# A change to a kernel

A Trainium2 kernel in raw Bass. Each change is traced through the code before it is run; then its result is given, and at the end why.

## The inputs

From the reference program:

~~~python
D_MODEL = 1024
BATCH = 1
SEQ = 256
DEPTH = 1
N_MIXERS = 4
EPS = 1e-6
CONV_WIDTH = 31
HGRN_EXPAND = 128
HGRN_HEADS = D_MODEL // HGRN_EXPAND
HGRN_CHUNK = 64
POOL_WINDOWS = (2, 4, 8, 16)
POOL_GROUPS = len(POOL_WINDOWS)
POOL_DIM = D_MODEL // POOL_GROUPS
SB_HEADS = 16
SB_HEAD_DIM = D_MODEL // SB_HEADS
SB_BLOCK = 128
MOE_GROUPS = 4
MOE_EXPERTS_PER_GROUP = 8
MOE_EXPERTS = MOE_GROUPS * MOE_EXPERTS_PER_GROUP
MOE_TOP_K = 2
MOE_HIDDEN = D_MODEL // 2
MOE_BLOCK = 128
DEPTH_2 = 2
N_A = DEPTH_2 // 2
N_B = DEPTH_2 - N_A
H_A = 16
NOPE_A = 64
ROPE_A = 32
V_A = 64
Q_LORA = 768
KV_LORA = 256
WIDTH_A = H_A * V_A
QBLOCK = 128
H_B = 16
HD_B = 64
WIDTH_B = H_B * HD_B
MOBA_BLOCK = 256
MOBA_TOPK = 3
QCHUNK = 8
THETA = 10000.0
LN_EPS = 1e-5
RMS_EPS = 1e-6
ALPHA = (2 * DEPTH_2) ** 0.25
BETA = (8 * DEPTH_2) ** (-0.25)
_drawn_inputs = setup_inputs
def setup_inputs(seed=0):
    out = dict(first_inputs(seed))
    for name, value in second_inputs(seed + 1).items():
        if name != "x":
            out[name + "_2"] = value
    return out
def setup_inputs(seed=0):
    import zlib
    import numpy as np
    out = dict(_drawn_inputs(seed))
    spreads = {}
    factors = {'ada_b': 3.007,
     'norm_mix_g': 5.403,
     'conv_b_in': 8.0,
     'conv_b_dw': 7.356,
     'conv_ln_g': 4.909,
     'conv_ln_b': 6.692,
     'moe_b_rg': 8.0,
     'moe_b_re': 8.0,
     'mla_q_norm_2': 8.0,
     'mla_kv_norm_2': 8.0}
    for name, (base, spread) in spreads.items():
        noise = np.random.default_rng([zlib.crc32(name.encode()), seed]).standard_normal(out[name].shape)
        drawn = base * np.exp(spread * noise) if base else spread * noise
        out[name] = __import__('jax').numpy.asarray(drawn.astype(out[name].dtype))
    for name, factor in factors.items():
        out[name] = (out[name] * factor).astype(out[name].dtype)
    return out
~~~

## The kernel

This version passes the check below. Parts that the changes do not touch are left out, as marked.

~~~python
from contextlib import ExitStack
import numpy as np
import concourse.bass as bass
from concourse import mybir
ALU = mybir.AluOpType
ACT = mybir.ActivationFunctionType
F32 = mybir.dt.float32
I32 = mybir.dt.int32
AX = mybir.AxisListType
P = 128
T = 256
NT = T // P
D = 1024
KD = D // P
TAPS = 31
EXPERTS = 32
GROUPS = 4
PER_GROUP = EXPERTS // GROUPS
HIDDEN = 512
KF = HIDDEN // P
SLOTS_A = 2 * T
WIN = 64
PADDED = SLOTS_A + WIN
NOWHERE = SLOTS_A
BIG = 1e30
EPS = 1e-6
LN_EPS = 1e-5
ALPHA = 4 ** 0.25
HEADS = 16
NOPE, ROPE = 64, 32
QK = NOPE + ROPE
HD = 64
KQ = 768 // P
KKV = 256 // P
SCALE_A = QK ** -0.5
SCALE_B = HD ** -0.5
SLOT = 4096
RING = 9
RING_C = 7
BODY = 3
LOOPS = EXPERTS // BODY
PEELED = EXPERTS - LOOPS * BODY
PE_TAPS = 13
DIAGS = 8
C_IDENT, C_ONES = 0, P
R_STRICT, R_IOTA = 0, P
R_IOTA32 = R_IOTA
R_IOTA2 = P + SLOTS_A
R_COLS = 2 * P + SLOTS_A
A_MASK, A_COS, A_SIN = 0, T, 2 * T
A_COLS = 3 * T
B_COS, B_SIN, B_ROT = 0, T, 2 * T
B_COLS = 2 * T + P
LOT0 = [("ada_b", 48), ("conv_b_in", 16), ("norm_mix_g", 8), ("norm_ffn_g", 8), ("final_g", 8),
        ("conv_b_dw", 8), ("conv_ln_g", 8), ("conv_ln_b", 8), ("c", 8)]
LOT1 = [("mla_q_norm_2", 6), ("mla_kv_norm_2", 2), ("ln_g_2", 16), ("ln_b_2", 16)]
COL = {}
_at = 0
for _name, _n in LOT0 + LOT1:
    COL[_name] = _at
    _at += _n
LOT0_ROWS = sum(n for _, n in LOT0)
LOT1_ROWS = sum(n for _, n in LOT1)
COL["dw"] = _at
PAR = _at + TAPS * KD
DW_ROWS = TAPS * KD // 2
def two_blocks(nc, A, out):
    with ExitStack() as ctx:
        def sb(name, shape, dt=F32):
            return ctx.enter_context(nc.sbuf_tensor(name, shape, dt))
        sems = {}
        def sem(name):
            if name not in sems:
                sems[name] = ctx.enter_context(nc.semaphore(name))
            return sems[name]
        R0 = RING * SLOT
        R = R0 + KD * T
        arena = sb("arena", [P, R + 13312])
        consts = sb("consts", [P, 2 * P])
        par = sb("par", [P, PAR])
        mod = sb("mod", [P, 48])
        der = sb("der", [P, 40])
        brow = sb("brow", [1, GROUPS + EXPERTS])
        table = sb("table", [1, 4 * EXPERTS + 4], I32)
        ps = [ctx.enter_context(nc.psum_tensor(f"bank{i}", [P, 512], F32)) for i in range(8)]
        def area(off, k, n):
            return arena[:, off:off + k * n].rearrange("p (k n) -> p k n", k=k)
        ident = consts[:, C_IDENT:C_IDENT + P]
        ones = consts[:, C_ONES:C_ONES + P]
        def col(name, j=0):
            return par[:, COL[name] + j:COL[name] + j + 1]
        a1, a2 = der[:, 8:16], der[:, 16:24]
# ... lines 93 to 101 left out
        diag = area(R + 11504, DIAGS, P)
# ... lines 103 to 143 left out
        out_tok = area(R, NT, D)
        final = area(R + 6144, KD, T)
        def slot(s, k=KD, n=512):
            return arena[:, s * SLOT:s * SLOT + k * n].rearrange("p (k n) -> p k n", k=k)
        use, fills, reads = {}, [0] * 8, [0] * 8
        def plan(name, b, readers=1, counted=1):
            use[name] = (b, fills[b], reads[b], reads[b] + readers)
            fills[b] += counted
            reads[b] += readers
        for j in range(KD):
            plan(("x", j), j % 4)
        plan("par", 4)
        plan("ms1", 7)
        plan(("ada", 0), 6)
        plan(("mod", 0), 5)
        for j in range(KD):
            plan(("glu_a", j), 2 * (j % 2))
            plan(("glu_g", j), 2 * (j % 2) + 1)
        for j in range(KD):
            plan(("conv", j), [4, 5, 0, 1][j % 4], counted=0)
        for g in (1, 2):
            plan(("ada", g), 6)
            plan(("mod", g), 3)
        plan("mean1", 2, readers=0)
        plan("var1", 7)
        for j in range(KD):
            plan(("proj1", j), j % 4)
        plan("ms2", 7)
        plan("logit", 5)
        for t in range(NT):
            for half in range(2):
                plan(("h2tok", t, half), 2 * t + half)
        plan("rank", 4, 1)
        for j in range(KD):
            plan(("gather", j), j % 4)
        BEFORE_EXPERTS = list(reads)
        for n in range(4):
            plan(("acc", n), 4 + n, readers=2, counted=0)
        plan("ms3", 7)
        for j in range(KQ + KKV):
            plan(("cq", j), j % 4)
        plan("msq", 7)
# ... lines 186 to 196 left out
        for layer in (0, 1):
            if layer:
                for n in range(2):
# ... lines 200 to 203 left out
                    plan(("rot", n, KD - 1), 4 + (KD - 1) % 2)
                    for w in range(KD if n else 4):
                        plan(("gate2", w) if n else ("v2", w // 2, w % 2), w % 4)
            for i in range(HEADS + 3):
# ... lines 208 to 217 left out
        for t in range(NT):
            for half in range(2):
                plan(("out", t, half), 2 * t + half)
        def may_fill(pe, name):
            b, _, before, _ = use[name]
            if before:
                pe.wait_ge(sem(f"bank{b}_read"), before)
            return ps[b]
        def filled(eng, name):
            b, n, _, _ = use[name]
            eng.wait_ge(sem(f"bank{b}_full"), n + 1)
            return ps[b]
        def full(name):
            return sem(f"bank{use[name][0]}_full")
        def read(name):
            return sem(f"bank{use[name][0]}_read")
        def moved(eng, name):
            b, _, _, after = use[name]
            eng.wait_ge(sem(f"bank{b}_read"), after)
        def cols(w, lo, n, k=KD):
            return w[:, lo:lo + n].rearrange("(k p) n -> p k n", p=P)
        chunks = []
        def chunk(name, s, parts, last):
            chunks.append((name, s, parts, last))
# ... lines 242 to 255 left out
        CHUNKS_A = len(chunks)
        assert CHUNKS_A % RING == 0
        def next_c():
            return (RING_C - 1 + len(chunks) - CHUNKS_A) % RING_C
# ... lines 260 to 274 left out
        for kind, w in (("kv", A["moba_w_kv_2"]), ("in", A["moba_w_in_2"][0])):
            for n in range(4):
                s = next_c()
                if n < 2:
                    last = ("raw", int(kind == "in"), 4 * n + 3)
                else:
                    last = ("v2", 1, n - 2) if kind == "kv" else ("gate2", 4 * n - 5)
                chunk((kind, n), s, [(slot(s), cols(w, 512 * n, 512))], last)
        for n in range(2):
# ... lines 284 to 286 left out
        for i, (name, s, parts, _) in enumerate(chunks):
            if i == CHUNKS_A:
                EXPERT_BASE = list(count)
                for e in range(EXPERTS):
                    for m in range(3):
                        count[3 * (e % BODY) + m] += 16
            count[s] += 16 * len(parts)
            landed[name], place[name] = count[s], s
        def arrived(eng, name):
            eng.wait_ge(sem(f"slot{place[name]}"), landed[name])
            return place[name]
        gu_full, silu_done, hid_ready = sem("gate_up_full"), sem("silu_done"), sem("hidden_ready")
        t_full, t_moved = sem("turned_full"), sem("turned_moved")
        y_full, y_moved, win_ready = sem("down_full"), sem("down_moved"), sem("window_ready")
        GU_BANK, Y_BANK, T_BANK = ps[0], ps[1], ps[2]
        ACC = ps[4:8]
        C_T = BODY
        expert_w = [A["moe_w_gate"][0], A["moe_w_up"][0], A["moe_w_down"][0]]
        def overflow(eng):
            eng.wait_ge(sem("table_ready"), 1)
            most = eng.value_load(table[0:1, EXPERTS:EXPERTS + 1], min_val=0, max_val=T)
            return most > WIN
        S_P1, S_P2, S_W1, S_W2 = 1000, 1002, 1004, 1006
        block = ctx.enter_context(nc.Block())
        @block.sync
        def _(sp):
            sp.dma_start(x_tok, A["x"][0].rearrange("(t p) n -> p t n", p=P)).then_inc(sem("x_in"), 16)
            def load(i):
                _, s, parts, _ = chunks[i]
                for dst, src in parts:
                    sp.dma_start(dst, src).then_inc(sem(f"slot{s}"), 16)
            for i in range(CHUNKS_A):
                if i >= RING:
                    filled(sp, chunks[i - RING][3])
                load(i)
            def load_matrix(e, b, m):
                s = 3 * b + m
                dst = slot(s) if m < 2 else slot(s, KF, D)
                src = expert_w[m][bass.ds(e, 1)].rearrange("e (k p) n -> p (e k) n", p=P)
                sp.dma_start(dst, src).then_inc(sem(f"slot{s}"), 16)
            for e in range(BODY):
                for m in range(3):
                    filled(sp, chunks[CHUNKS_A - RING + 3 * e + m][3])
                    load_matrix(e, e, m)
            with sp.Fori(0, LOOPS - 1) as it:
                for b in range(BODY):
                    sp.wait_ge(gu_full, it * BODY + (b + 1))
                    load_matrix(it * BODY + (BODY + b), b, 0)
                    load_matrix(it * BODY + (BODY + b), b, 1)
                    sp.wait_ge(y_full, it * BODY + (b + 1))
                    load_matrix(it * BODY + (BODY + b), b, 2)
            for b in range(PEELED):
                e = LOOPS * BODY + b
                sp.wait_ge(gu_full, e - BODY + 1)
                load_matrix(e, b, 0)
                load_matrix(e, b, 1)
                sp.wait_ge(y_full, e - BODY + 1)
                load_matrix(e, b, 2)
            with sp.If(overflow(sp)):
                sp.wait_ge(y_full, EXPERTS)
                with sp.Fori(0, EXPERTS) as e:
                    sp.wait_ge(sem("over_done"), e * 3 + 1)
                    for m in range(3):
                        dst = slot(m) if m < 2 else slot(m, KF, D)
                        sp.dma_start(dst, expert_w[m][bass.ds(e, 1)].rearrange("e (k p) n -> p (e k) n", p=P)) \
                            .then_inc(sem("over_in"), 16)
                sp.wait_ge(sem("over_done"), 3 * EXPERTS + 1)
            for i in range(CHUNKS_A, len(chunks)):
                n = i - CHUNKS_A
                s = chunks[i][1]
                if n >= RING_C:
                    filled(sp, chunks[i - RING_C][3])
                elif s == RING_C - 1:
                    sp.wait_ge(gu_full, LOOPS * BODY)
                elif s < 3 * PEELED:
                    e = LOOPS * BODY + s // 3
                    sp.wait_ge(gu_full if s % 3 < 2 else y_full, e + 1)
                load(i)
            for t in range(NT):
                sp.wait_ge(sem(f"out_ready{t}"), 2)
                sp.dma_start(out[0, t * P:(t + 1) * P, :], out_tok[:, t, :]).then_inc(sem("out_done"), 16)
            sp.wait_ge(sem("out_done"), 16 * NT)
        @block.gpsimd
        def _(pool):
# ... lines 371 to 373 left out
            for j in range(KD):
                for w in range(PE_TAPS):
                    if made >= DIAGS:
                        pool.wait_ge(sem("diag_used"), made - DIAGS + 1)
                    pool.tensor_scalar(diag[:, made % DIAGS, :], ident, col("dw", w * KD + j), 0.0,
                                       ALU.mult, ALU.add).then_inc(sem("diag_ready"), 1)
# ... lines 380 to 386 left out
            pool.wait_ge(sem("table_ready"), 1)
            def window(e, r, b, ready):
                place = e if r == 0 else e + (4 + EXPERTS * r)
                ranks = small[:, P * r:P * (r + 1)].rearrange("p (q e) -> p q e", q=2 * NT)
                pool.tensor_copy(own[:, b, :].unsqueeze(2), ranks[:, :, bass.ds(e, 1)]).then_inc(sem("own_ready"), 1)
                pool.wait_ge(sem("own_ready"), e + 1 if r == 0 else e * 3 + (EXPERTS + r))
                at = pool.value_load(table[0:1, bass.ds(place, 1)], min_val=0, max_val=SLOTS_A)
                pool.tensor_copy(xw[b], xg[:, :, bass.ds(at, WIN)])
                for t in range(NT):
                    ins = pool.tensor_scalar(weighted[b][:, t, :], rc[:, R_IOTA2:R_IOTA2 + P], own[:, b, t:t + 1],
                                             own[:, b, NT + t:NT + t + 1], ALU.is_equal, ALU.mult)
                ins.then_inc(ready, 1)
            with pool.Fori(0, LOOPS) as it:
                for b in range(BODY):
# ... lines 401 to 420 left out
            def scale_probs(n):
                pool.wait_ge(sem("sum_inverse"), n + 1)
                b = n % 4
                pool.tensor_scalar(prob[:, b, 0:P], prob[:, b, 0:P], srec[:, b, 0:1], 0.0, ALU.mult, ALU.add)
                pool.tensor_scalar(prob[:, b, P:3 * P], prob[:, b, P:3 * P], srec[:, b, 1:2], 0.0,
                                   ALU.mult, ALU.add).then_inc(sem("probs_ready"), 1)
# ... lines 427 to 437 left out
        def _(act):
            def rows_of(name):
                a = A[name]
                n = len(a.shape)
                flat = a if n == 1 else a.rearrange("a b -> (a b)")
                return flat.rearrange("(r n) -> r n", n=P)
            act.dma_start(consts[:, :], A["k_base"]).then_inc(sem("consts_in"), 16)
            for lot, names in ((0, LOT0), (1, LOT1)):
                at = 0
                for name, n in names:
                    act.dma_start(rows[at:at + n, lot, :], rows_of(name)).then_inc(sem("rows_in"), 16)
                    at += n
            dwr = A["conv_w_dw"][0].rearrange("w (k n) -> (w k) n", n=P)
            for half in range(2):
                act.dma_start(rows[0:DW_ROWS, 2 + half, :], dwr[half * DW_ROWS:(half + 1) * DW_ROWS, :]) \
                    .then_inc(sem("rows_in"), 16)
            act.dma_start(brow[:, 0:GROUPS], A["moe_b_rg"]).then_inc(sem("router_in"), 16)
            act.dma_start(brow[:, GROUPS:GROUPS + EXPERTS], A["moe_b_re"]).then_inc(sem("router_in"), 16)
            def norm_std(name, n, eps):
                bank = filled(act, name)
                to = std if name in ("ms1", "var1", "ms2") else std2
                act.activation(to, bank[:, 0:T], ACT.Sqrt, bias=eps, scale=1.0 / n).then_inc(read(name), 1)
            for j in range(KD):
                moved(act, ("x", j))
                act.activation(sq[:, j, :], xT[:, j, :], ACT.Square).then_inc(sem("squared0"), 1)
            moved(act, "par")
            act.activation(cact[:, :, :], par[:, COL["c"]:COL["c"] + 8].unsqueeze(2).broadcast_to((P, KD, 32)),
                           ACT.Silu).then_inc(sem("c_ready"), 1)
            act.wait_ge(sem("eps_ready"), 2)
            norm_std("ms1", D, eps6)
            moved(act, ("mod", 0))
            for j in range(KD):
                act.wait_ge(sem("h_scaled"), j + 1)
                act.activation(h[:, j, :], h[:, j, :], ACT.Identity, bias=mod[:, j:j + 1]) \
                    .then_inc(sem("h_ready"), 1)
            for j in range(KD):
                bank = filled(act, ("glu_g", j))
                if j >= 4:
                    moved(act, ("glu_a", j - 4))
                act.activation(sg[:, j % 4, :], bank[:, 0:T], ACT.Sigmoid, bias=col("conv_b_in", KD + j)) \
                    .then_inc(read(("glu_g", j)), 1)
            for j in range(KD):
                act.wait_ge(sem("conv_done"), j + 1)
                bank = ps[use[("conv", j)][0]]
                act.activation(y[:, j, :], bank[:, 0:T], ACT.Identity, bias=col("conv_b_dw", j)) \
                    .then_inc(read(("conv", j)), 1)
            for j in range(KD):
                act.wait_ge(sem("centred1"), j + 1)
                act.activation(sq[:, j, :], y[:, j, :], ACT.Square).then_inc(sem("squared1"), 1)
            norm_std("var1", D, eps6)
            for j in range(KD):
                act.wait_ge(sem("normed1"), j + 1)
                act.activation(h[:, j, :], y[:, j, :], ACT.Silu, bias=col("conv_ln_b", j)) \
                    .then_inc(sem("act_ready"), 1)
            for j in range(KD):
                moved(act, ("proj1", j))
                act.activation(sq[:, j, :], xT[:, j, :], ACT.Square).then_inc(sem("squared2"), 1)
                if j == 0:
                    act.dma_start(rc, A["k_route"]).then_inc(sem("route_in"), 16)
                    act.dma_start(wr[:, :, 0:GROUPS], cols(A["moe_w_rg"][0], 0, GROUPS)) \
                        .then_inc(sem("router_in"), 16)
                    act.dma_start(wr[:, :, GROUPS:36], cols(A["moe_w_re"][0], 0, EXPERTS)) \
                        .then_inc(sem("router_in"), 16)
            norm_std("ms2", D, eps6)
            for j in range(KD):
                act.wait_ge(sem("h2_scaled"), j + 1)
                act.activation(h2[:, j, :], scaled[:, j, :], ACT.Identity, bias=mod[:, 24 + j:25 + j]) \
                    .then_inc(sem("h2_ready"), 1)
            for t in range(NT):
# ... lines 507 to 515 left out
            for j in range(0, KD, 2):
                bank = filled(act, ("gather", j))
                act.activation(xg[:, j, 0:SLOTS_A], bank[:, :], ACT.Copy).then_inc(read(("gather", j)), 1)
            def silu(full_sem, n, done):
                act.wait_ge(full_sem, n)
                act.activation(silu_g, GU_BANK[WIN:2 * WIN, :], ACT.Silu).then_inc(done, 1)
            def move_turned(full_sem, n, b, done):
                act.wait_ge(full_sem, n)
                act.activation(turned_e[b], T_BANK[:, :], ACT.Copy).then_inc(done, 1)
            silu(gu_full, 1, silu_done)
            with act.Fori(0, LOOPS) as it:
# ... lines 527 to 589 left out
            def out_norm(layer):
                for j in range(KD):
                    act.wait_ge(sem("centred2"), KD * layer + j + 1)
                    act.activation(sq2[:, j, :], xT[:, j, :], ACT.Square).then_inc(sem("squared4"), 1)
                norm_std(("var2", layer), D, eps5)
                for j in range(KD):
                    act.wait_ge(sem("normed2"), KD * layer + j + 1)
                    to = final if layer else xT
                    act.activation(to[:, j, :], xT[:, j, :], ACT.Identity, bias=col("ln_b_2", KD * layer + j)) \
                        .then_inc(sem("layer_ready"), 1)
# ... lines 600 to 624 left out
        def _(pe):
# ... lines 626 to 628 left out
            for j in range(KD):
# ... lines 630 to 632 left out
                mm.then_inc(full(("x", j)), 1)
            pe.wait_ge(sem("rows_in"), 16 * (len(LOT0) + len(LOT1) + 2))
            bank = may_fill(pe, "par")
            for lot, n, at in ((0, LOT0_ROWS, 0), (1, LOT1_ROWS, LOT0_ROWS), (2, DW_ROWS, COL["dw"]),
                               (3, DW_ROWS, COL["dw"] + DW_ROWS)):
                mm = pe.transpose(bank[:, at:at + n], rows[0:n, lot, :], ident[0:n, 0:n])
            mm.then_inc(full("par"), 1)
            def total(name, src, tiles, ready):
                bank = may_fill(pe, name)
                for k in range(tiles):
                    ready(k)
                    mm = pe.matmul(bank[:, 0:T], ones, src[:, k, :], start=(k == 0), stop=(k == tiles - 1))
                mm.then_inc(full(name), 1)
            def project(name, w, lo, m, rhs, k0=0, n=T, at=0, part=0, tiles=KD, done=True, ready=None):
                bank = ps[use[name][0]]
                for k in range(tiles):
                    if ready:
                        ready(k)
                    mm = pe.matmul(bank[part:part + m, at:at + n], w[:, k, lo:lo + m], rhs[:, k0 + k, :],
                                   start=(k == 0), stop=(k == tiles - 1))
                if done:
                    mm.then_inc(full(name), 1)
            total("ms1", sq, KD, lambda k: pe.wait_ge(sem("squared0"), k + 1))
            def ada(g):
                pe.wait_ge(sem("c_ready"), 1)
                bank = may_fill(pe, ("ada", g))
                for i in range(4):
                    w = slot(arrived(pe, ("ada", 4 * g + i)))
                    for k in range(KD):
                        for c in range(4):
                            mm = pe.matmul(bank[32 * c:32 * c + 32, i * P:(i + 1) * P], cact[:, k, :],
                                           w[:, k, c * P:(c + 1) * P], start=(k == 0), stop=(k == KD - 1),
                                           skip_group_check=True)
                mm.then_inc(full(("ada", g)), 1)
            def ada_columns(g):
                bank = may_fill(pe, ("mod", g))
                moved(pe, ("ada", g))
                for i in range(4):
                    mm = pe.transpose(bank[:, i * P:(i + 1) * P], ada_rows[:, i * P:(i + 1) * P], ident)
                mm.then_inc(full(("mod", g)), 1)
            ada(0)
            ada_columns(0)
            for n in range(4):
                w = slot(arrived(pe, ("glu", n)))
                for jj in range(2):
                    j = 2 * n + jj
                    may_fill(pe, ("glu_a", j))
                    project(("glu_a", j), w, jj * P, P, h,
                            ready=(lambda k: pe.wait_ge(sem("h_ready"), k + 1)) if j == 0 else None)
                    may_fill(pe, ("glu_g", j))
                    project(("glu_g", j), w, 256 + jj * P, P, h)
            made = 0
            for j in range(KD):
                name = ("conv", j)
                bank = may_fill(pe, name)
                pe.wait_ge(sem("u_edge"), 1)
                moved(pe, ("glu_a", j))
                for w in range(PE_TAPS):
                    pe.wait_ge(sem("diag_ready"), made + 1)
                    mm = pe.matmul(bank[:, 0:T], diag[:, made % DIAGS, :], u[:, j, w:w + T],
                                   start=(w == 0), stop=(w == PE_TAPS - 1))
                    mm.then_inc(sem("diag_used"), 1)
                    made += 1
            for g in (1, 2):
                ada(g)
                ada_columns(g)
            total("mean1", y, KD, lambda k: moved(pe, ("conv", k)))
            total("var1", sq, KD, lambda k: pe.wait_ge(sem("squared1"), k + 1))
            for n in range(2):
                w = slot(arrived(pe, ("proj1", n)))
                for j in range(4 * n, 4 * n + 4):
                    may_fill(pe, ("proj1", j))
                    project(("proj1", j), w, (j % 4) * P, P, h,
                            ready=(lambda k: pe.wait_ge(sem("act_ready"), k + 1)) if j == 0 else None)
            total("ms2", sq, KD, lambda k: pe.wait_ge(sem("squared2"), k + 1))
            pe.wait_ge(sem("router_in"), 64)
            bank = may_fill(pe, "logit")
            for t in range(NT):
                for k in range(KD):
                    pe.wait_ge(sem("h2_ready"), k + 1)
                    pe.matmul(bank[:, t * 64:t * 64 + 36], h2[:, k, t * P:(t + 1) * P], wr[:, k, :],
                              start=(k == 0), stop=False)
                mm = pe.matmul(bank[:, t * 64:t * 64 + 36], ones[0:1, :], brow[0:1, :], start=False, stop=True)
            mm.then_inc(full("logit"), 1)
            for t in range(NT):
                for half in range(2):
                    name = ("h2tok", t, half)
                    bank = may_fill(pe, name)
                    for j in range(4):
                        mm = pe.transpose(bank[:, j * P:(j + 1) * P], h2[:, 4 * half + j, t * P:(t + 1) * P], ident)
                    mm.then_inc(full(name), 1)
            pe.wait_ge(sem("chosen"), 1)
            pe.wait_ge(sem("route_in"), 16)
            bank = may_fill(pe, "rank")
            strict = rc[:, R_STRICT:R_STRICT + P]
            picked = small[:, 384:448].rearrange("p (t e) -> p t e", t=NT)
# ... lines 729 to 733 left out
            for j in range(KD):
                name = ("gather", j)
                bank = may_fill(pe, name)
                for t in range(NT):
                    pe.wait_ge(sem("sel_ready"), t + 1)
# ... lines 739 to 748 left out
            def gate_up(b, wu, wg):
                for k in range(KD):
                    for half, w in ((0, wu), (1, wg)):
                        mm = pe.matmul(GU_BANK[half * WIN:(half + 1) * WIN, :], xw[b][:, k, :], w[:, k, :],
                                       start=(k == 0), stop=(k == KD - 1), skip_group_check=True)
                return mm
            def turn(b):
                for t in range(NT):
                    lo = KF * WIN + t * P
                    pe.transpose(T_BANK[:, lo:lo + P], weighted[b][:, t, :], ident)
                for f in range(KF):
                    mm = pe.transpose(T_BANK[:, f * WIN:(f + 1) * WIN], hid[:, f * P:(f + 1) * P],
                                      ident[0:WIN, 0:WIN])
                return mm
            def down(b, w):
                for f in range(KF):
                    for half in range(2):
                        mm = pe.matmul(Y_BANK[half * WIN:(half + 1) * WIN, :], hid_t[b][:, f, :],
                                       w[:, f, half * 512:(half + 1) * 512], start=(f == 0), stop=(f == KF - 1),
                                       skip_group_check=True)
                return mm
            def combine(b):
                for j in range(4):
                    for half in range(2):
                        rows_ = slice(half * WIN, (half + 1) * WIN)
                        mm = pe.matmul(ACC[2 * half + j // 2][:, (j % 2) * T:(j % 2 + 1) * T],
                                       y_e[rows_, j * P:(j + 1) * P], comb[b][rows_, :],
                                       start=False, stop=False, skip_group_check=True)
                return mm
            def step(e, b, uses, first=0):
# ... lines 779 to 790 left out
                if first != 2:
                    pe.wait_ge(y_moved, e - 1)
                    combine(b2)
                pe.wait_ge(sem(f"slot{3 * b1 + 2}"), (uses or last_uses)(3 * b1 + 2, -1 if b == 0 else 0))
                pe.wait_ge(t_moved, e)
                down(b1, slot(3 * b1 + 2, KF, D)).then_inc(y_full, 1)
            def last_uses(s, back):
                return (LOOPS + 1 + back) * 16 + EXPERT_BASE[s]
# ... lines 799 to 808 left out
            with pe.If(overflow(pe)):
                with pe.Fori(0, EXPERTS) as e:
                    pe.wait_ge(sem("over_in"), e * 48 + 48)
                    for r in range(3):
# ... lines 813 to 820 left out
                        combine(0).then_inc(sem("over_done"), 1)
            total("ms3", sq2, KD, lambda k: pe.wait_ge(sem("squared3"), k + 1))
            for n in range(2):
                w = slot(arrived(pe, ("cq", n)))
                for j in range(4 * n, 4 * n + 4):
                    may_fill(pe, ("cq", j))
                    project(("cq", j), w, (j % 4) * P, P, xT,
                            ready=(lambda k: pe.wait_ge(sem("x_normed"), k + 1)) if j == 0 else None)
            total("msq", sq2, KQ, lambda k: pe.wait_ge(sem("squared5"), k + 1))
            bank = may_fill(pe, "mskv")
            for k in range(KKV):
# ... lines 832 to 858 left out
            for n in range(4):
                w = slot(arrived(pe, ("uq", n)), KQ, 384)
                for p in (2 * n, 2 * n + 1):
                    name = ("q", p)
                    may_fill(pe, name)
                    for half in range(2):
                        project(name, w, ((2 * p + half) % 4) * QK, QK, cq, at=half * T, tiles=KQ, done=half == 1)
            def attention(layer, q_of, k_of, ready):
                for i in range(HEADS + 3):
                    if i < HEADS:
# ... lines 869 to 895 left out
            def out_layer(layer):
                for n in range(2):
                    w = slot(arrived(pe, ("wo", layer, n)))
                    for j in range(4 * n, 4 * n + 4):
                        may_fill(pe, ("proj2", layer, j))
                        project(("proj2", layer, j), w, (j % 4) * P, P, o,
                                ready=(lambda k: moved(pe, ("o", layer, k))) if j == 0 else None)
                total(("mean2", layer), xT, KD, lambda k: moved(pe, ("proj2", layer, k)))
                total(("var2", layer), sq2, KD, lambda k: pe.wait_ge(sem("squared4"), KD * layer + k + 1))
            def ready_a(i):
                if i == 0:
                    pe.wait_ge(sem("krope_spread"), 1)
                    for p in range(HEADS // 2 - 4, HEADS // 2):
                        moved(pe, ("kn", p))
                    pe.wait_ge(sem("mla_in"), 16)
                    for t in range(NT):
                        for n in range(2):
                            moved(pe, ("v1", t, n))
                pe.wait_ge(sem("q_ready"), i // 2 + 1)
            attention(0, lambda i: qh[0:QK, i, :], lambda i: kh[0:QK, i, :], ready_a)
            out_layer(0)
            def rotate(n, j):
                name = ("rot", n, j)
                bank = may_fill(pe, name)
                moved(pe, ("raw", n, j))
                pe.matmul(bank[:, 0:T], bc[:, B_ROT:B_ROT + P], raw_b[:, j, :], start=True, stop=True) \
                    .then_inc(full(name), 1)
            for n, kind in enumerate(("kv", "in")):
                for j in range(KD):
# ... lines 925 to 927 left out
                    project(("raw", n, j), w, (j % 4) * P, P, xT,
                            ready=(lambda k: pe.wait_ge(sem("layer_ready"), k + 1)) if n == j == 0 else None)
                    if j == 1 and n == 0:
                        pe.wait_ge(sem("moba_in"), 16)
# ... lines 932 to 950 left out
            def ready_b(i):
                if i == 0:
                    for t in range(NT):
                        for n in range(2):
                            moved(pe, ("v2", t, n))
                pe.wait_ge(sem("turned"), KD + i // 2 + 1)
            attention(1, lambda i: qb[HD * (i % 2):HD * (i % 2) + HD, i // 2, :],
                      lambda i: kb[HD * (i % 2):HD * (i % 2) + HD, i // 2, :], ready_b)
            out_layer(1)
            for t in range(NT):
                for half in range(2):
                    name = ("out", t, half)
                    bank = may_fill(pe, name)
                    for j in range(4):
                        pe.wait_ge(sem("layer_ready"), KD + 4 * half + j + 1)
# ... lines 966 to 968 left out
        def _(dve):
            steps = [0]
            def then(ins):
                steps[0] += 1
                ins.then_inc(sem("vector_step"), 1)
                dve.wait_ge(sem("vector_step"), steps[0])
            rstd_count = [0]
            def inverse(name, parked):
                moved(dve, name)
                dve.reciprocal(parked, std if name in ("ms1", "var1", "ms2") else std2) \
                    .then_inc(sem("rstd_ready"), 1)
                rstd_count[0] += 1
                dve.wait_ge(sem("rstd_ready"), rstd_count[0])
                return parked
            def rstd_of(name):
                return inverse(name, ps[use[name][0]][:, T:2 * T])
            dve.memset(eps6, EPS).then_inc(sem("eps_ready"), 1)
            dve.memset(eps5, LN_EPS).then_inc(sem("eps_ready"), 1)
            for j in range(KD):
                bank = filled(dve, ("x", j))
                dve.tensor_copy(xT[:, j, :], bank[:, 0:T]).then_inc(read(("x", j)), 1)
            bank = filled(dve, "par")
            dve.tensor_copy(par[:, :], bank[:, 0:PAR]).then_inc(read("par"), 1)
            rstd = rstd_of("ms1")
            dve.memset(u[:, :, 0:TAPS - 1], 0.0).then_inc(sem("u_edge"), 1)
            moved(dve, "par")
            def modulation(g):
                bank = filled(dve, ("ada", g))
                dve.tensor_copy(ada_rows, bank[:, :]).then_inc(read(("ada", g)), 1)
                bank = filled(dve, ("mod", g))
                dve.tensor_tensor(mod[:, 16 * g:16 * g + 16].rearrange("p (i c) -> p i c", i=4),
                                  bank[:, :].rearrange("p (i c n) -> p i c n", i=4, c=4)[:, :, :, 0],
                                  par[:, 16 * g:16 * g + 16].rearrange("p (i c) -> p i c", i=4),
                                  ALU.add).then_inc(read(("mod", g)), 1)
                moved(dve, ("mod", g))
            modulation(0)
            then(dve.scalar_tensor_tensor(out=a1, in0=mod[:, 8:16], scalar=1.0,
                                          in1=par[:, COL["norm_mix_g"]:COL["norm_mix_g"] + 8],
                                          op0=ALU.add, op1=ALU.mult))
            for j in range(KD):
                moved(dve, ("x", j))
                dve.scalar_tensor_tensor(out=h[:, j, :], in0=xT[:, j, :], scalar=a1[:, j:j + 1], in1=rstd,
                                         op0=ALU.mult, op1=ALU.mult).then_inc(sem("h_scaled"), 1)
            for j in range(KD):
                bank = filled(dve, ("glu_a", j))
                moved(dve, ("glu_g", j))
                dve.scalar_tensor_tensor(out=u[:, j, TAPS - 1:], in0=bank[:, 0:T], scalar=col("conv_b_in", j),
                                         in1=sg[:, j % 4, :], op0=ALU.add, op1=ALU.mult) \
                    .then_inc(read(("glu_a", j)), 1)
            dve.wait_ge(sem("u_edge"), 1)
            taps = TAPS - PE_TAPS
            for j in range(0, KD, 2):
                for w in range(taps):
                    for c in range(2):
                        name = ("conv", j + c)
                        bank = ps[use[name][0]]
                        if w == 0:
                            moved(dve, ("glu_a", j + c))
                            dve.wait_ge(sem("diag_used"), PE_TAPS * (j + c + 1))
                        else:
                            dve.wait_ge(sem("tap_done"), (j // 2) * 2 * (taps - 1) + 2 * (w - 1) + c + 1)
                        done = sem("conv_done") if w == taps - 1 else sem("tap_done")
                        dve.scalar_tensor_tensor(out=bank[:, 0:T], in0=u[:, j + c, PE_TAPS + w:PE_TAPS + w + T],
                                                 scalar=col("dw", (PE_TAPS + w) * KD + j + c), in1=bank[:, 0:T],
                                                 op0=ALU.mult, op1=ALU.add).then_inc(done, 1)
            modulation(1)
            modulation(2)
            then(dve.scalar_tensor_tensor(out=a2, in0=mod[:, 32:40], scalar=1.0,
                                          in1=par[:, COL["norm_ffn_g"]:COL["norm_ffn_g"] + 8],
                                          op0=ALU.add, op1=ALU.mult))
            bank = filled(dve, "mean1")
            for j in range(KD):
                moved(dve, ("conv", j))
                dve.scalar_tensor_tensor(out=y[:, j, :], in0=bank[:, 0:T], scalar=-1.0 / D, in1=y[:, j, :],
                                         op0=ALU.mult, op1=ALU.add).then_inc(sem("centred1"), 1)
            dve.wait_ge(sem("centred1"), KD)
            rstd = rstd_of("var1")
            for j in range(KD):
                dve.scalar_tensor_tensor(out=y[:, j, :], in0=y[:, j, :], scalar=col("conv_ln_g", j), in1=rstd,
                                         op0=ALU.mult, op1=ALU.mult).then_inc(sem("normed1"), 1)
            for j in range(KD):
                bank = filled(dve, ("proj1", j))
                dve.scalar_tensor_tensor(out=xT[:, j, :], in0=bank[:, 0:T], scalar=mod[:, 16 + j:17 + j],
                                         in1=xT[:, j, :], op0=ALU.mult, op1=ALU.add) \
                    .then_inc(read(("proj1", j)), 1)
            rstd = rstd_of("ms2")
            for j in range(KD):
                moved(dve, ("proj1", j))
                dve.scalar_tensor_tensor(out=scaled[:, j, :], in0=xT[:, j, :], scalar=a2[:, j:j + 1], in1=rstd,
                                         op0=ALU.mult, op1=ALU.mult).then_inc(sem("h2_scaled"), 1)
            def tmp(at, n, e):
                return small[:, at:at + n * e].rearrange("p (t e) -> p t e", t=n)
            def wide(a, n):
                return a.unsqueeze(2).broadcast_to((P, NT, n))
# ... lines 1063 to 1156 left out
            for j in range(1, KD, 2):
                bank = filled(dve, ("gather", j))
                dve.tensor_copy(xg[:, j, 0:SLOTS_A], bank[:, :]).then_inc(read(("gather", j)), 1)
            def gated(done):
                dve.tensor_tensor(hid, GU_BANK[0:WIN, :], silu_g, ALU.mult).then_inc(done, 1)
            def move_result(done):
                dve.tensor_copy(y_e, Y_BANK[:, :]).then_inc(done, 1)
            dve.wait_ge(silu_done, 1)
            gated(hid_ready)
# ... lines 1166 to 1256 left out
            def merge(layer, p):
                name = ("o", layer, p)
                bank = filled(dve, name)
                dve.tensor_tensor(o[:, p, :], bank[:, 0:T], gate[:, p, :], ALU.mult).then_inc(read(name), 1)
# ... lines 1261 to 1296 left out
_USED = ["x", "c", "ada_w", "ada_b", "norm_mix_g", "norm_ffn_g", "final_g", "conv_w_in", "conv_b_in",
# ... lines 1298 to 1301 left out
def shape_constants():
# ... lines 1303 to 1308 left out
    def tables(dim):
        inv = np.float32(10000.0) ** (-np.arange(0, dim, 2, dtype=np.float32) / np.float32(dim))
        ang = np.arange(T, dtype=np.float32)[None, :] * inv.astype(np.float32)[:, None]
        ang = np.concatenate([ang, ang], 0)
        return np.cos(ang), np.sin(ang)
# ... lines 1314 to 1326 left out
    moba = np.concatenate([np.tile(cos, (2, 1)), np.tile(sin, (2, 1)), rot], 1)
    return {"k_base": base, "k_route": route, "k_mla": mla, "k_moba": moba}
def kernel(**inputs):
# ... lines 1330 to 1336 left out
    for name, a in given.items():
        arrays[f"in_{name}"] = a
        A[name] = nc.dram_tensor(f"in_{name}", a.shape, mybir.dt.from_np(a.dtype), kind="ExternalInput").ap()
    out = nc.dram_tensor("out_0", (1, T, D), F32, kind="ExternalOutput").ap()
# ... lines 1341 to 1344 left out
~~~

## The check

Each version is built for the chip and then run in the instruction-level simulator with its race detector on. The run must end, and the outputs must be finite and agree with the reference within bounds. A version can fail by a data race, a semaphore race, a deadlock, NaN or inf, wrong values, a read of memory that it has not written, or a refusal by the build. The simulator fills memory that was never written with NaN and refuses most reads of bytes that still belong to an earlier tile.

## Change 1, to the kernel above

~~~diff
--- before.py
+++ after.py
@@ -40,7 +40,7 @@
 BODY = 3
 LOOPS = EXPERTS // BODY
 PEELED = EXPERTS - LOOPS * BODY
-PE_TAPS = 13
+PE_TAPS = 6
 DIAGS = 8
 C_IDENT, C_ONES = 0, P
 R_STRICT, R_IOTA = 0, P
@@ -159,12 +159,12 @@
         for j in range(KD):
             plan(("glu_a", j), 2 * (j % 2))
             plan(("glu_g", j), 2 * (j % 2) + 1)
-        for j in range(KD):
-            plan(("conv", j), [4, 5, 0, 1][j % 4], counted=0)
+        for pair in range(KD // 2):
+            plan(("conv", pair), 4 + pair % 2, readers=2, counted=0)
         for g in (1, 2):
             plan(("ada", g), 6)
-            plan(("mod", g), 3)
-        plan("mean1", 2, readers=0)
+            plan(("mod", g), 7)
+        plan("mean1", 6, readers=0)
         plan("var1", 7)
         for j in range(KD):
             plan(("proj1", j), j % 4)
@@ -311,6 +311,7 @@
         @block.sync
         def _(sp):
             sp.dma_start(x_tok, A["x"][0].rearrange("(t p) n -> p t n", p=P)).then_inc(sem("x_in"), 16)
+            sp.wait_ge(sem("rows_in"), 16 * (len(LOT0) + len(LOT1) + 2))
             def load(i):
                 _, s, parts, _ = chunks[i]
                 for dst, src in parts:
@@ -470,17 +471,28 @@
                 act.wait_ge(sem("h_scaled"), j + 1)
                 act.activation(h[:, j, :], h[:, j, :], ACT.Identity, bias=mod[:, j:j + 1]) \
                     .then_inc(sem("h_ready"), 1)
-            for j in range(KD):
+            def sigmoid(j):
                 bank = filled(act, ("glu_g", j))
                 if j >= 4:
                     moved(act, ("glu_a", j - 4))
                 act.activation(sg[:, j % 4, :], bank[:, 0:T], ACT.Sigmoid, bias=col("conv_b_in", KD + j)) \
                     .then_inc(read(("glu_g", j)), 1)
-            for j in range(KD):
-                act.wait_ge(sem("conv_done"), j + 1)
-                bank = ps[use[("conv", j)][0]]
-                act.activation(y[:, j, :], bank[:, 0:T], ACT.Identity, bias=col("conv_b_dw", j)) \
-                    .then_inc(read(("conv", j)), 1)
+            def convolved(pair):
+                act.wait_ge(sem("conv_done"), 2 * pair + 2)
+                bank = ps[use[("conv", pair)][0]]
+                for c in range(2):
+                    j = 2 * pair + c
+                    act.activation(y[:, j, :], bank[:, c * T:(c + 1) * T], ACT.Identity, bias=col("conv_b_dw", j)) \
+                        .then_inc(read(("conv", pair)), 1)
+            for j in range(5):
+                sigmoid(j)
+            convolved(0)
+            sigmoid(5)
+            sigmoid(6)
+            convolved(1)
+            sigmoid(7)
+            convolved(2)
+            convolved(3)
             for j in range(KD):
                 act.wait_ge(sem("centred1"), j + 1)
                 act.activation(sq[:, j, :], y[:, j, :], ACT.Square).then_inc(sem("squared1"), 1)
@@ -672,31 +684,36 @@
                 mm.then_inc(full(("mod", g)), 1)
             ada(0)
             ada_columns(0)
-            for n in range(4):
-                w = slot(arrived(pe, ("glu", n)))
-                for jj in range(2):
-                    j = 2 * n + jj
-                    may_fill(pe, ("glu_a", j))
-                    project(("glu_a", j), w, jj * P, P, h,
-                            ready=(lambda k: pe.wait_ge(sem("h_ready"), k + 1)) if j == 0 else None)
-                    may_fill(pe, ("glu_g", j))
-                    project(("glu_g", j), w, 256 + jj * P, P, h)
-            made = 0
-            for j in range(KD):
-                name = ("conv", j)
-                bank = may_fill(pe, name)
+            def glu(j):
+                w = slot(arrived(pe, ("glu", j // 2)))
+                may_fill(pe, ("glu_a", j))
+                project(("glu_a", j), w, (j % 2) * P, P, h,
+                        ready=(lambda k: pe.wait_ge(sem("h_ready"), k + 1)) if j == 0 else None)
+                may_fill(pe, ("glu_g", j))
+                project(("glu_g", j), w, 256 + (j % 2) * P, P, h)
+            def convolve(j):
+                bank = may_fill(pe, ("conv", j // 2))
                 pe.wait_ge(sem("u_edge"), 1)
                 moved(pe, ("glu_a", j))
                 for w in range(PE_TAPS):
+                    made = j * PE_TAPS + w
                     pe.wait_ge(sem("diag_ready"), made + 1)
-                    mm = pe.matmul(bank[:, 0:T], diag[:, made % DIAGS, :], u[:, j, w:w + T],
-                                   start=(w == 0), stop=(w == PE_TAPS - 1))
+                    mm = pe.matmul(bank[:, (j % 2) * T:(j % 2 + 1) * T], diag[:, made % DIAGS, :],
+                                   u[:, j, w:w + T], start=(w == 0), stop=(w == PE_TAPS - 1))
                     mm.then_inc(sem("diag_used"), 1)
-                    made += 1
-            for g in (1, 2):
-                ada(g)
-                ada_columns(g)
-            total("mean1", y, KD, lambda k: moved(pe, ("conv", k)))
+            glu(0)
+            for j in range(1, KD + 1):
+                if j < KD:
+                    glu(j)
+                if j == KD:
+                    ada(2)
+                convolve(j - 1)
+                if j == 4:
+                    ada(1)
+                if j == 5:
+                    ada_columns(1)
+            ada_columns(2)
+            total("mean1", y, KD, lambda k: moved(pe, ("conv", k // 2)))
             total("var1", sq, KD, lambda k: pe.wait_ge(sem("squared1"), k + 1))
             for n in range(2):
                 w = slot(arrived(pe, ("proj1", n)))
@@ -992,15 +1009,17 @@
             rstd = rstd_of("ms1")
             dve.memset(u[:, :, 0:TAPS - 1], 0.0).then_inc(sem("u_edge"), 1)
             moved(dve, "par")
-            def modulation(g):
+            def ada_row(g):
                 bank = filled(dve, ("ada", g))
                 dve.tensor_copy(ada_rows, bank[:, :]).then_inc(read(("ada", g)), 1)
+            def modulation(g):
                 bank = filled(dve, ("mod", g))
                 dve.tensor_tensor(mod[:, 16 * g:16 * g + 16].rearrange("p (i c) -> p i c", i=4),
                                   bank[:, :].rearrange("p (i c n) -> p i c n", i=4, c=4)[:, :, :, 0],
                                   par[:, 16 * g:16 * g + 16].rearrange("p (i c) -> p i c", i=4),
                                   ALU.add).then_inc(read(("mod", g)), 1)
                 moved(dve, ("mod", g))
+            ada_row(0)
             modulation(0)
             then(dve.scalar_tensor_tensor(out=a1, in0=mod[:, 8:16], scalar=1.0,
                                           in1=par[:, COL["norm_mix_g"]:COL["norm_mix_g"] + 8],
@@ -1009,36 +1028,50 @@
                 moved(dve, ("x", j))
                 dve.scalar_tensor_tensor(out=h[:, j, :], in0=xT[:, j, :], scalar=a1[:, j:j + 1], in1=rstd,
                                          op0=ALU.mult, op1=ALU.mult).then_inc(sem("h_scaled"), 1)
-            for j in range(KD):
+            def merge_glu(j):
                 bank = filled(dve, ("glu_a", j))
                 moved(dve, ("glu_g", j))
                 dve.scalar_tensor_tensor(out=u[:, j, TAPS - 1:], in0=bank[:, 0:T], scalar=col("conv_b_in", j),
                                          in1=sg[:, j % 4, :], op0=ALU.add, op1=ALU.mult) \
                     .then_inc(read(("glu_a", j)), 1)
+            taps = TAPS - PE_TAPS
+            def tap(pair, first_tap, last_tap):
+                bank = ps[use[("conv", pair)][0]]
+                for w in range(first_tap, last_tap):
+                    for c in range(2):
+                        j = 2 * pair + c
+                        if w == 0:
+                            moved(dve, ("glu_a", j))
+                            dve.wait_ge(sem("diag_used"), PE_TAPS * (2 * pair + 2))
+                        else:
+                            dve.wait_ge(sem("tap_done"), pair * 2 * (taps - 1) + 2 * (w - 1) + c + 1)
+                        done = sem("conv_done") if w == taps - 1 else sem("tap_done")
+                        to = bank[:, c * T:(c + 1) * T]
+                        dve.scalar_tensor_tensor(out=to, in0=u[:, j, PE_TAPS + w:PE_TAPS + w + T],
+                                                 scalar=col("dw", (PE_TAPS + w) * KD + j), in1=to,
+                                                 op0=ALU.mult, op1=ALU.add).then_inc(done, 1)
             dve.wait_ge(sem("u_edge"), 1)
-            taps = TAPS - PE_TAPS
-            for j in range(0, KD, 2):
-                for w in range(taps):
-                    for c in range(2):
-                        name = ("conv", j + c)
-                        bank = ps[use[name][0]]
-                        if w == 0:
-                            moved(dve, ("glu_a", j + c))
-                            dve.wait_ge(sem("diag_used"), PE_TAPS * (j + c + 1))
-                        else:
-                            dve.wait_ge(sem("tap_done"), (j // 2) * 2 * (taps - 1) + 2 * (w - 1) + c + 1)
-                        done = sem("conv_done") if w == taps - 1 else sem("tap_done")
-                        dve.scalar_tensor_tensor(out=bank[:, 0:T], in0=u[:, j + c, PE_TAPS + w:PE_TAPS + w + T],
-                                                 scalar=col("dw", (PE_TAPS + w) * KD + j + c), in1=bank[:, 0:T],
-                                                 op0=ALU.mult, op1=ALU.add).then_inc(done, 1)
-            modulation(1)
+            merge_glu(0)
+            merge_glu(1)
+            for pair in range(KD // 2):
+                if pair < KD // 2 - 1:
+                    merge_glu(2 * pair + 2)
+                if pair == 2:
+                    ada_row(1)
+                if pair == 3:
+                    modulation(1)
+                    ada_row(2)
+                tap(pair, 0, taps // 2)
+                if pair < KD // 2 - 1:
+                    merge_glu(2 * pair + 3)
+                tap(pair, taps // 2, taps)
             modulation(2)
             then(dve.scalar_tensor_tensor(out=a2, in0=mod[:, 32:40], scalar=1.0,
                                           in1=par[:, COL["norm_ffn_g"]:COL["norm_ffn_g"] + 8],
                                           op0=ALU.add, op1=ALU.mult))
             bank = filled(dve, "mean1")
             for j in range(KD):
-                moved(dve, ("conv", j))
+                moved(dve, ("conv", j // 2))
                 dve.scalar_tensor_tensor(out=y[:, j, :], in0=bank[:, 0:T], scalar=-1.0 / D, in1=y[:, j, :],
                                          op0=ALU.mult, op1=ALU.add).then_inc(sem("centred1"), 1)
             dve.wait_ge(sem("centred1"), KD)
~~~

### Trace

1. The diff, hunk by hunk.
   - `PE_TAPS` goes from 13 to 6. This sets the diag products per j, `diag_used`, `diag_ready` and the DVE tap count.
   - Plan: conv goes to one bank per pair (4 or 5, two readers, uncounted), mod 1 and 2 to bank 7, mean1 to bank 6.
   - SP: a wait on `rows_in` is added before the weight loads.
   - ACT: sigmoid and convolved are interleaved.
   - PE: `glu(j)` and `convolve(j)` are interleaved, with `ada(1)`, `ada_columns(1)` and `ada(2)` placed between them.
   - DVE: `ada_row` is split from `modulation`, and `merge_glu` and `tap` are interleaved. The mean1 loop uses `("conv", j // 2)`.

2. Read counters of the moved banks.
   - Bank 4: par takes reads 0 to 1, pair 0 takes 1 to 3, pair 2 takes 3 to 5.
   - Bank 5: mod 0 takes 0 to 1, pair 1 takes 1 to 3, pair 3 takes 3 to 5.
   - `convolved(pair)` issues two increments of `read(("conv", pair))`, which matches `readers=2`.
   - Bank 6: ada 0, 1 and 2 end at 1, 2 and 3. mean1 waits for 3 and adds none.
   - Bank 7: ms1 ends at 1, mod 1 at 2, mod 2 at 3, and var1 waits for 3.
   - The counts agree.

3. Does mod 1 in bank 7 overwrite the rstd of ms1, parked in columns T:2T?
   - `ada_columns(1)` writes all 512 columns after waiting, on bank 7, only for bank7_read >= 1, an ACT increment.
   - PE has passed `h_ready` >= 8 in `glu(0)`. That follows `h_scaled` 8, the last DVE read of the parked rstd.
   - The overwrite is therefore ordered.

4. Do the two halves of a conv bank disturb each other?
   - `convolve(0)` writes columns 0:256 and `convolve(1)` writes 256:512 with `start=(w == 0)`. The start clears the has_written bits of the whole bank, as the Trainium skill's PSUM page states, but not the data.
   - Group 0 is finished by then, because matmuls complete in program order, and nothing accumulates on it through PE again.
   - DVE touches the bank only after `diag_used` >= 6 * (2 * pair + 2), which is 12 for pair 0 and 48 for pair 3.
   - ACT reads after `conv_done` >= 2 * pair + 2. PE refills bank 4 for pair 2 after bank4_read >= 3.
   - No two engines are in the bank together.

5. Tap counters, with taps = 25.
   - Each pair adds 2 * 24 = 48 to `tap_done`.
   - For pair 1, w = 1, c = 0, the wait is 48 + 0 + 0 + 1 = 49, the first increment of that pair.
   - For pair 3, w = 24, c = 1, the wait is 144 + 46 + 2 = 192, the last increment.
   - The split at `taps // 2` = 12 keeps the order. `made = j * PE_TAPS + w` runs 0 to 47 in the order GPSIMD builds the diagonals; the shown ring wait is `made - DIAGS + 1`.

6. The SP wait: 16 * (9 + 4 + 2) = 240. ACT issues 9 + 4 + 2 row transfers after only the consts load, none of which waits on SP's weight loads. It can be met.

7. Interleaving, first trips.
   - PE issues glu 0, glu 1, conv 0, glu 2, conv 1, glu 3, conv 2, glu 4, conv 3, `ada(1)`.
   - DVE issues merge 0, 1, 2, first half of tap 0, merge 3, rest of tap 0, merge 4, first half of tap 1, merge 5, rest of tap 1.
   - merge 2 needs glu 2 and sigmoid 2. glu 2 needs merge 0 and sigmoid 0 for its banks. tap 0 needs conv 1, which needs merge 1.
   - ACT runs sigmoid 0 to 4. sigmoid 4 needs glu 4, which needs merge 2 and sigmoid 2, and conv 2 before it on PE needs merge 2 and the mod 0 read. These trips advance.

8. Middle trips.
   - At j = 5 PE issues `glu(5)`, `convolve(4)`, then `ada_columns(1)`.
   - `convolve(4)` needs bank4_read >= 3 from `convolved(0)`, which follows sigmoid 4 and tap 0, and it needs merge 4. Both come.
   - sigmoid 5 then runs, merge 5 follows, and tap 1 ends, since conv 3 is done.
   - The chunk order behind `arrived(pe, ("ada", ...))` is in left-out lines and is not guessed at.

9. Does `ada_columns(1)` on PE have what it waits for?
   - It executes `may_fill(pe, ("mod", 1))`, bank7_read >= 1, which is met. Then `moved(pe, ("ada", 1))`, which is bank6_read >= 2.
   - Increment 1 came from `ada_row(0)`. Increment 2 is `read(("ada", g))` in `ada_row(1)` on DVE. mean1 has no reader and ada 2 comes later, so nothing else supplies it.
   - On DVE, the trip pair = 2 begins with `if pair < KD // 2 - 1: merge_glu(2 * pair + 2)`, which is `merge_glu(6)`. Only after it comes `if pair == 2: ada_row(1)`.

10. What does `merge_glu(6)` wait for?
   - `filled(dve, ("glu_a", 6))`: bank 0 was filled by x 0, x 4, glu_a 0, 2 and 4, so its index is 5 and the wait is bank0_full >= 6. Conv no longer uses bank 0 and was never counted.
   - The sixth increment is made by `project(("glu_a", 6), ...)` inside `glu(6)`, in the PE trip j = 6. That lies after `ada_columns(1)` of trip j = 5 in PE's stream.
   - PE waits for DVE's `ada_row(1)`, DVE waits in `merge_glu(6)` for PE's `glu(6)`, and each wanted instruction lies behind the blocked one on its own engine. This is a closed cycle on every schedule.
   - ACT cannot break it: `sigmoid(6)` waits for glu_g 6, also made in `glu(6)`.

11. Remaining places.
   - `ada_row(2)` overwrites `ada_rows` after `modulation(1)` has waited for the mod 1 fill, so PE's transposes have read it.
   - On PE, `ada(2)` precedes `convolve(7)`, and DVE's `ada_row(2)` needs only `ada(2)`. That place has no cycle of its own.
   - y is now written while `h` is still read by the later glu products. The offsets of those areas are left out; the later Silu from y into h shows two live buffers.
   - mean1 waits on each `("conv", k // 2)` for both reads.

12. Weighing. Bank sharing, counters and the parked rstd hold. The cycle of steps 9 and 10 rests on printed lines only, needs no timing, and comes before the conv phase ends. No earlier printed access was found unordered. The forecast is that PE stops at bank6_read >= 2 and DVE at bank0_full >= 6, and the run never ends.

Verdict before the run: it deadlocks (chance of passing: 3 in 100).

### Result

The version deadlocked.

~~~text
DeadlockException: Deadlock detected!
simulate(): machine quiescent with 24 timeline(s) still parked — deadlock:
  core 0 I-1968: parked on SemWait { wait: SyncWait { sync_type: semaphore, id: 181, ant_name: Some("bank6_read"), wait_mode: sem_ge_imm, wait_value: Some(2), wait_reg: None }, receive_overhead_ns: 29 }
  core 0 I-314: parked on SemWait { wait: SyncWait { sync_type: semaphore, id: 132, ant_name: Some("diag_used"), wait_mode: sem_ge_imm, wait_value: Some(31), wait_reg: None }, receive_overhead_ns: 35 }
[cut]
~~~

## Trying a fix

Steps 9 and 10 found this cycle: `bank6_read` >= 2 is PE's wait in `ada_columns(1)`. `diag_used` >= 31 is GPSIMD's ring wait for product 38, after five convolutions of six taps. DVE's line is cut. Moving the transposes behind `glu(6)` breaks the cycle.

~~~diff
--- before.py
+++ after.py
@@ -711,5 +711,5 @@
                 if j == 4:
                     ada(1)
-                if j == 5:
+                if j == 6:
                     ada_columns(1)
             ada_columns(2)
~~~

`glu(6)` now precedes the wait, so DVE's `merge_glu(6)` and then `ada_row(1)` can complete. `convolve(5)` is also issued, and `modulation(1)` still comes later on DVE. The later `ada(2)` and `ada_columns(2)` find their reads, and all counts stay the same. The remaining risk is an overlap of `y`, `h`, `sg` or `ada_rows` in left-out offsets, which the deadlock may have hidden. Chance of passing: 84 in 100.

The patched version passed the check.

The pass confirms that placing `ada_columns(1)` after `glu(6)` cures the cycle: `merge_glu(6)` and `ada_row(1)` no longer wait on a product behind PE's own wait. The patched version was not run on a chip. The patch adds no wait and keeps the interleaving, only one PE trip later for these transposes. Moving `ada_row(1)` before `merge_glu(6)` on DVE is another place to mend it by the printed order.

## Why change 1 failed

The rule comes from the code: each engine runs its own stream in order and waits for a semaphore value, so an increment that lies behind the blocked wait never comes. Before the change PE issued all `glu` products and DVE all merges ahead of groups 1 and 2. A chip would hang too; the Trainium skill's page on hangs names an unsatisfiable set of semaphore waits as a cause. The failing version was not run there.

The trace in hindsight. The real cause was reached before the run; steps 9 and 10 decided it. The printed message bears out the PE half, while DVE's wait stays derived from the code. Step 8 left the chunk order to left-out lines, and the result shows that PE got past `ada(1)`. Step 11 left the offsets of y and h open; the patched version's pass shows no fault there in the simulator.

To carry over. When work on two engines is interleaved by hand, write both instruction orders side by side and, for each wait, check that the instruction that supplies it does not lie, directly or through other engines, behind a wait for something the waiting engine issues only later.
